# A change to a kernel

A Trainium2 kernel in Tile for eight cores. Each change is traced through the code before it is run; then its result is given, and at the end why.

## The reference

~~~python
import jax, jax.numpy as jnp
from jax import lax
import numpy as np
D_MODEL = 1024
BATCH = 1
SEQ = 1024
DEPTH = 2
D_A = D_MODEL
CONV_W = 3
D_B = D_MODEL
DH_B = 128
G_B = D_B // DH_B
CHUNK = 128
D_C = D_MODEL
DH_C = 64
H_C = D_C // DH_C
QBLK = 128
IN_AB = 4 * D_A + 3 * D_B
IN_C = 4 * D_C
N_EVEN = (DEPTH + 1) // 2
N_ODD = DEPTH // 2
EPS = 1e-6
kernel_name = "hybrid_conv_sgmlp_stickbreak_adaln"
def rms_norm(x, g):
    xf = x.astype(jnp.float32)
    y = xf * lax.rsqrt(jnp.mean(xf * xf, axis=-1, keepdims=True) + EPS)
    return (y * g.astype(jnp.float32)).astype(x.dtype)
def conv_sgmlp_mixer(h, w_in, conv_w, sg_norm, sg_w, sg_b, w_out):
    bsz, s, _ = h.shape
    proj = h @ w_in
    cuts = [D_A, 2 * D_A, 3 * D_A, 4 * D_A, 4 * D_A + D_B, 4 * D_A + 2 * D_B]
    a_b, a_c, a_x, a_z, b_u, b_v, b_z = jnp.split(proj, cuts, axis=-1)
    conv = lax.conv_general_dilated(
        a_c * a_x, conv_w[:, None, :].astype(h.dtype), window_strides=(1,),
        padding=[(CONV_W - 1, 0)], dimension_numbers=('NWC', 'WIO', 'NWC'),
        feature_group_count=D_A)
    y_a = a_b * conv * jax.nn.silu(a_z)
    nc = s // CHUNK
    v = rms_norm(b_v.reshape(bsz, nc, CHUNK, G_B, DH_B), sg_norm)
    mask = jnp.tril(jnp.ones((CHUNK, CHUNK), dtype=bool))
    w_s = jnp.where(mask[None], sg_w, 0.0)
    sgate = jnp.einsum('gts,bcsgd->bctgd', w_s, v) + sg_b.T[:, :, None]
    y_b = b_u * sgate.reshape(bsz, s, D_B) * jax.nn.silu(b_z)
    return jnp.concatenate([y_a, y_b], axis=-1) @ w_out
def stick_breaking_attention(q, k, v):
    bsz, s, h, dh = q.shape
    nb = s // QBLK
    qf = q.astype(jnp.float32) * (dh ** -0.5)
    kf = k.astype(jnp.float32)
    vf = v.astype(jnp.float32)
    q_blocks = qf.reshape(bsz, nb, QBLK, h, dh).transpose(1, 0, 2, 3, 4)
    key_pos = jnp.arange(s)
    def block(args):
        qb, i = args
        qpos = i * QBLK + jnp.arange(QBLK)
        z = jnp.einsum('bthd,bshd->bhts', qb, kf)
        causal = key_pos[None, :] < qpos[:, None]
        log_beta = jax.nn.log_sigmoid(z)
        log_1mb = jnp.where(causal, log_beta - z, 0.0)
        suffix = lax.cumsum(log_1mb, axis=3, reverse=True) - log_1mb
        w = jnp.where(causal, jnp.exp(log_beta + suffix), 0.0)
        return jnp.einsum('bhts,bshd->bthd', w, vf)
    out = lax.map(block, (q_blocks, jnp.arange(nb)))
    return out.transpose(1, 0, 2, 3, 4).reshape(bsz, s, h, dh).astype(q.dtype)
def stick_breaking_mixer(h, w_in, q_norm, k_norm, w_out):
    bsz, s, _ = h.shape
    q, k, v, z = jnp.split(h @ w_in, 4, axis=-1)
    q = rms_norm(q.reshape(bsz, s, H_C, DH_C), q_norm)
    k = rms_norm(k.reshape(bsz, s, H_C, DH_C), k_norm)
    v = v.reshape(bsz, s, H_C, DH_C)
    o = stick_breaking_attention(q, k, v).reshape(bsz, s, D_C)
    return (o * jax.nn.silu(z)) @ w_out
def setup_float32(seed: int = 0) -> dict:
    key = jax.random.key(0)
    ks = jax.random.split(key, 16)
    def nrm(k, shape, scale):
        return jax.random.normal(k, shape, jnp.float32) * scale
    return {
        "x": nrm(ks[0], (BATCH, SEQ, D_MODEL), 1.0),
        "c": nrm(ks[1], (BATCH, D_MODEL), 1.0),
        "ln_g": 1.0 + nrm(ks[2], (DEPTH, D_MODEL), 0.1),
        "ada_w": nrm(ks[3], (DEPTH, D_MODEL, 3 * D_MODEL), D_MODEL ** -0.5),
        "ada_b": nrm(ks[4], (DEPTH, 3 * D_MODEL), 0.1),
        "w_in_ab": nrm(ks[5], (N_EVEN, D_MODEL, IN_AB), D_MODEL ** -0.5),
        "conv_w": nrm(ks[6], (N_EVEN, CONV_W, D_A), CONV_W ** -0.5),
        "sg_norm": 1.0 + nrm(ks[7], (N_EVEN, G_B, DH_B), 0.1),
        "sg_w": nrm(ks[8], (N_EVEN, G_B, CHUNK, CHUNK), CHUNK ** -0.5),
        "sg_b": 1.0 + nrm(ks[9], (N_EVEN, G_B, CHUNK), 0.1),
        "w_out_ab": nrm(ks[10], (N_EVEN, D_A + D_B, D_MODEL), (D_A + D_B) ** -0.5),
        "w_in_c": nrm(ks[11], (N_ODD, D_MODEL, IN_C), D_MODEL ** -0.5),
        "q_norm": 1.0 + nrm(ks[12], (N_ODD, DH_C), 0.1),
        "k_norm": 1.0 + nrm(ks[13], (N_ODD, DH_C), 0.1),
        "w_out_c": nrm(ks[14], (N_ODD, D_C, D_MODEL), D_C ** -0.5),
    }
def reference_float32(x, c, ln_g, ada_w, ada_b, w_in_ab, conv_w, sg_norm, sg_w, sg_b,
              w_out_ab, w_in_c, q_norm, k_norm, w_out_c):
    c_act = jax.nn.silu(c)
    for l in range(DEPTH):
        mod = c_act @ ada_w[l] + ada_b[l]
        shift, scale, gate = jnp.split(mod, 3, axis=-1)
        h = rms_norm(x, ln_g[l]) * (1.0 + scale[:, None, :]) + shift[:, None, :]
        i = l // 2
        if l % 2 == 0:
            out = conv_sgmlp_mixer(h, w_in_ab[i], conv_w[i], sg_norm[i], sg_w[i],
                                   sg_b[i], w_out_ab[i])
        else:
            out = stick_breaking_mixer(h, w_in_c[i], q_norm[i], k_norm[i], w_out_c[i])
        x = x + gate[:, None, :] * out
    return x
_drawn_inputs = setup_float32
def setup_float32(seed=0):
    import zlib
    import numpy as np
    out = dict(_drawn_inputs(seed))
    spreads = {}
    factors = {'q_norm': 5.259, 'k_norm': 4.702}
    for name, (base, spread) in spreads.items():
        noise = np.random.default_rng([zlib.crc32(name.encode()), seed]).standard_normal(out[name].shape)
        drawn = base * np.exp(spread * noise) if base else spread * noise
        out[name] = __import__('jax').numpy.asarray(drawn.astype(out[name].dtype))
    for name, factor in factors.items():
        out[name] = (out[name] * factor).astype(out[name].dtype)
    return out
def setup_inputs():
    return {k: jnp.asarray(v).astype(jnp.bfloat16) for k, v in setup_float32(0).items()}
def reference(**inputs):
    out = reference_float32(**{k: v.astype(jnp.float32) for k, v in inputs.items()})
    return jax.tree.map(lambda v: v.astype(jnp.bfloat16), out)
~~~

## The kernel

This version passes the check below.

~~~python
from concourse import bass, mybir
dt = mybir.dt
AF = mybir.ActivationFunctionType
ALU = mybir.AluOpType
ET = mybir.EngineType
BF, FP = dt.bfloat16, dt.float32
S8 = ("core_a", "core_b", "hbm")
GROUPS = [list(range(8))]
EPS = 1e-6
NEG = -60000.0
D = 1024
HT = 512
OT = 64
LNEXP = "natural_log_exp_and_others"
def input_shard_spec():
    return {
        "ada_w": (None, None, S8),
        "ada_b": (None, S8),
        "conv_w": (None, None, S8),
        "sg_norm": (None, S8, None),
        "sg_w": (None, S8, None, None),
        "sg_b": (None, S8, None),
    }
def kernel(tc, ins, outs):
    nc = tc.nc
    out = outs[0]
    pe, act, dve, pool, sp = nc.tensor, nc.scalar, nc.vector, nc.gpsimd, nc.sync
    x = ins["x"][0]
    def after(i, j, sync=True):
        cls = mybir.DependencyClass.Sync if sync else mybir.DependencyClass.NoSync
        tc.add_manual_dep(i.ins, j.ins.name, mybir.DependencyInfo(cls, mybir.DependencyReason.DATA), reason="order")
    with tc.sbuf_pool(name="sb", bufs=1) as sb, tc.sbuf_pool(name="wk", bufs=3) as wk, tc.psum_pool(
        name="ps", bufs=1
    ) as ps, tc.manual_schedule(engines={ET.PE, ET.Activation, ET.DVE}):
        turn = [0]
        def pair(name, dtype=FP, slot=None):
            if slot is None:
                slot = turn[0] % 3
            turn[0] = slot + 1
            return ps.tile([128, 2, HT], dtype, name=name, tag=f"pp{slot}", bufs=1)
        def obank(name, shape=(128, HT)):
            return ps.tile(list(shape), FP, name=name, tag="o", bufs=1)
        def misc(shape, dtype, name):
            return ps.tile(shape, dtype, name=name, tag="misc", bufs=1)
        def allgather(dst, src, pat, stream, kw="repeat"):
            with tc.collective(replica_groups=GROUPS, shared_outs=[dst], sems=1, stream=stream) as cc:
                (r,) = cc.sems
                inc = cc.remote_dma_broadcast_einops(dst, src, remote_sem=r, **{kw: pat})
                cc.wait_inc(r, inc, acquire=[dst])
        last = [None]
        def load(dst, src, gate=None):
            i = sp.dma_start(out=dst, in_=src)
            if last[0] is not None:
                after(i, last[0], sync=False)
            if gate is not None:
                after(i, gate)
            last[0] = i
            return i
        rows = sb.tile([30, 128], BF, name="rows")
        rows2 = sb.tile([5, 128], BF, name="rows2")
        act.preload_act_table_set("silu_and_others")
        act.dma_start(out=rows[0:8, :], in_=ins["c"][0].rearrange("(k p) -> k p", p=128))
        act.dma_start(out=rows[8:24, :], in_=ins["ln_g"].rearrange("l (k p) -> (l k) p", p=128))
        act.dma_start(out=rows[24:30, :], in_=ins["ada_b"].rearrange("l (k p) -> (l k) p", p=128))
        ada = [sb.tile([128, 8, 384], BF, name="ada0", tag="ada")]
        adav = ins["ada_w"].rearrange("l (k p) c -> l p k c", p=128)
        pid = sp.partition_id()
        xo = sb.tile([128, D], BF, name="xo")
        xov = x.rearrange("(c r i) d -> r c i d", c=4, r=8)[bass.ds(pid, 1)]
        load(xo[:], xov.rearrange("o c i d -> c (o i) d"))
        load(ada[0][:], adav[0])
        w0 = [sb.tile([128, 8, 128], BF, name=f"w0_{j}", tag=f"w0_{j}") for j in range(7)]
        w0v = ins["w_in_ab"][0].rearrange("(k p) (j r c) -> j p k r c", p=128, j=7, r=8)
        w1 = [sb.tile([128, 8, 128], BF, name=f"w1_{j}") for j in range(4)]
        w1v = ins["w_in_c"][0].rearrange("(k p) (j r c) -> j p k r c", p=128, j=4, r=8)
        def load_slice(w, v, j, gate=None):
            return load(w[j][:], v[j][:, :, bass.ds(pid, 1), :].rearrange("p k o c -> p k (o c)"), gate)
        JB, JC, JX, JZ, JU, JV, JG = range(7)
        QJ, KJ, VJ, ZJ = range(4)
        load_slice(w0, w0v, JZ)
        def load_half(n, gate=None):
            t = slice(4 * n, 4 * n + 4)
            load(w0[JG][:, t, :], w0v[JG][:, t, bass.ds(pid, 1), :].rearrange("p k o c -> p k (o c)"), gate)
        load_half(0)
        sgn = sb.tile([128, 128], BF, name="sgn")
        pool.memset(sgn[:], 0.0)
        sgb = sb.tile([128, 128], BF, name="sgb")
        pool.memset(sgb[:], 0.0)
        def const(name, v):
            t = sb.tile([128, 128], BF, name=name)
            pool.memset(t[:], v)
            return t
        ones = const("ones", 1.0)
        ident = sb.tile([128, 128], BF, name="ident")
        pool.affine_select(ident[:], ones[:], [[-1, 128]], ALU.is_equal, 0.0, base=0, channel_multiplier=1)
        mhalf = sb.tile([128, 4], FP, name="mhalf")
        pool.memset(mhalf[:], -0.5)
        epst = sb.tile([128, 1], FP, name="epst")
        pool.memset(epst[:], EPS)
        ssq = wk.tile([128, 2], FP, name="ssq")
        junk = [wk.tile([128, HT], BF, name=f"junk{i}", tag="b1k", bufs=5) for i in range(2)]
        act.activation(junk[0][:], xo[:, 0:HT], AF.Square, accum_out=ssq[:, 0:1])
        pt = misc([128, 30], BF, "pt")
        pe.transpose(pt[:], rows[:], ident[0:30, 0:30])
        wz = sb.tile([128, HT], BF, name="wz")
        dve.memset(wz[:], 0.0)
        warm = pair("warm")
        def warmup(n):
            for i in range(n):
                pe.matmul(warm[:, i % 2, :], ident[:], wz[:], start=True, stop=True)
        warmup(7)
        colv = sb.tile([128, 30], FP, name="colv")
        dve.tensor_copy(colv[:], pt[:])
        cact = sb.tile([128, 8], BF, name="cact")
        act.activation(cact[:], colv[:, 0:8], AF.Silu)
        act.dma_start(out=rows2[0:3, :], in_=ins["conv_w"][0])
        for i, nm in ((3, "q_norm"), (4, "k_norm")):
            for h in range(2):
                act.dma_start(out=rows2[i : i + 1, h * 64 : h * 64 + 64], in_=ins[nm][:, :])
        sgw = sb.tile([128, 128], BF, name="sgw")
        act.dma_start(out=sgw[:], in_=ins["sg_w"][0, 0])
        act.dma_start(out=sgn[0:1, :], in_=ins["sg_norm"][0])
        act.dma_start(out=sgb[0:1, :], in_=ins["sg_b"][0])
        dve.tensor_tensor_reduce(junk[1][:], xo[:, HT:D], xo[:, HT:D], 1.0 / D, EPS, ALU.mult, ALU.add, ssq[:, 1:2])
        ms = wk.tile([128, 1], FP, name="ms")
        dve.scalar_tensor_tensor(ms[:], ssq[:, 0:1], 1.0 / D, ssq[:, 1:2], ALU.mult, ALU.add)
        rs = wk.tile([128, 1], FP, name="rs")
        pool.tensor_tensor(rs[:], ms[:], mhalf[:, 0:1], ALU.pow)
        xhat = wk.tile([128, D], BF, name="xhat", tag="b1k", bufs=5)
        dve.tensor_scalar(xhat[:], xo[:], rs[:], None, ALU.mult)
        px = pair("px", BF)
        pxv = px[:].rearrange("p a b -> p (a b)").rearrange("p (k t) -> p k t", k=8)
        po = pair("po", BF)
        pov = po[:].rearrange("p a b -> p (a b)").rearrange("p (k t) -> p k t", k=8)
        xhT = [sb.tile([128, 8, n], BF, name=f"xhT{h}") for h, n in enumerate((32, 32, OT))]
        def mod_matvec(l):
            pm = misc([128, 3], FP, f"pm{l}") if l == 0 else ps.tile([128, 3], FP, name=f"pm{l}", tag="o", bufs=1)
            for b in range(3):
                for k in range(8):
                    pe.matmul(pm[:, b : b + 1], ada[l][:, k, b * 128 : b * 128 + 128], cact[:, k : k + 1], start=k == 0, stop=k == 7)
            mm = sb.tile([128, 3], FP, name=f"modm{l}")
            i = dve.tensor_tensor(mm[:], pm[:], colv[:, 24 + 3 * l : 27 + 3 * l], ALU.add)
            ma = sb.tile([128, 8, 3], FP, name=f"moda{l}")
            allgather(ma[:], mm[:], "R p f -> S p R f", f"mod{l}")
            return ma, i
        def mod_finish(l, ma):
            mv = sb.tile([128, 24], FP, name=f"modv{l}")
            i = dve.tensor_copy(mv[:], ma[:].rearrange("p r b -> p (r b)"))
            a = sb.tile([128, 8], FP, name=f"a{l}")
            dve.scalar_tensor_tensor(a[:], mv[:, 8:16], 1.0, colv[:, 8 + 8 * l : 16 + 8 * l], ALU.add, ALU.mult)
            return a, mv[:, 0:8], mv[:, 16:24], i
        for k in range(8):
            pe.transpose(pxv[:, k, :], xhat[:, k * 128 : k * 128 + 128], ident[:])
        xq = [sb.tile([128, 8, 8, 32], BF, name=f"xq{c}", tag=("xg0", "xq1")[c]) for c in range(2)]
        xg = {1: sb.tile([128, 8, 8, OT], BF, name="xg1", tag="xg1")}
        for c in range(2):
            if c:
                ma0, mm0 = mod_matvec(0)
            dve.tensor_copy(xhT[c][:], pxv[:, :, 32 * c : 32 * c + 32])
            allgather(xq[c][:], xhT[c][:], "R p k f -> S p R k f", f"xa{c}")
        load_half(1, mm0)
        for k in range(8):
            pe.transpose(pov[:, k, :], xo[:, k * 128 : k * 128 + 128], ident[:])
        xoT = sb.tile([128, 8, 128], BF, name="xoT")
        act.copy(xoT[:], pov)
        a0, shift0, gate0, mv0 = mod_finish(0, ma0)
        warmup(9)
        for j in (JC, JX):
            load_slice(w0, w0v, j, mv0)
        for j in (JV, JB, JU):
            load_slice(w0, w0v, j, mv0)
        hist = [mv0, mv0]
        ada.append(sb.tile([128, 8, 384], BF, name="ada1", tag="ada"))
        def paced(dst, src):
            hist.append(load(dst, src, hist[-2]))
        wo = [sb.tile([128, 8, D], BF, name=f"wo{i}", tag=f"wo{i}") for i in range(2)]
        wov = ins["w_out_ab"][0].rearrange("(b k p) c -> b p k c", p=128, b=2)
        for c in range(2):
            cs = slice(c * HT, c * HT + HT)
            for b in range(2):
                for i in range(2):
                    paced(wo[b][:, 4 * i : 4 * i + 4, cs], wov[b][:, 4 * i : 4 * i + 4, cs])
            if c == 1:
                paced(ada[1][:], adav[1])
        for j in (QJ, KJ):
            hist.append(load_slice(w1, w1v, j, hist[-2]))
        negones = const("negones", -1.0)
        blk = const("blk", 0.0)
        zeros = const("zeros", 0.0)
        big = const("big", 1e38)
        amask = sb.tile([128, 128], BF, name="amask")
        lmask = sb.tile([128, 128], BF, name="lmask")
        wmask = sb.tile([128, 128], BF, name="wmask")
        negtri = sb.tile([128, 128], BF, name="negtri")
        pool.affine_select(negtri[:], negones[:], [[-1, 128]], ALU.is_ge, 0.0, base=0, channel_multiplier=1)
        pool.affine_select(amask[:], zeros[:], [[1, 128]], ALU.is_gt, NEG, base=0, channel_multiplier=-1)
        pool.affine_select(wmask[:], ones[:], [[1, 128]], ALU.is_gt, 0.0, base=0, channel_multiplier=-1)
        pool.affine_select(lmask[:], big[:], [[1, 128]], ALU.is_gt, 0.0, base=0, channel_multiplier=-1)
        pool.memset(blk[0:64, 0:64], 1.0)
        pool.memset(blk[64:128, 64:128], 1.0)
        pc = sb.tile([128, 2 + D], BF, name="pc")
        pool.memset(pc[:, 0:2], 0.0)
        kT = sb.tile([128, D], BF, name="kT")
        vn1 = sb.tile([128, 8, 128], BF, name="vn1")
        vT = sb.tile([128, 1 + D], BF, name="vT")
        pool.memset(vT[:, 0:1], 0.0)
        h0T = [sb.tile([128, 2, 2, HT], BF, name=f"h0T{k}", tag=f"h0T{k}") for k in range(4)]
        def nat(ap):
            return ap.rearrange("p r (c i) -> p c r i", c=2)
        def mod0(dst, src, k, eng=0):
            if eng == 2:
                pool.tensor_scalar(dst, src, a0[:, k : k + 1], shift0[:, k : k + 1], ALU.mult, ALU.add)
                return
            if eng == 1:
                act.activation(dst, src, AF.Identity, bias=shift0[:, k : k + 1], scale=a0[:, k : k + 1])
                return
            dve.tensor_scalar(dst, src, a0[:, k : k + 1], shift0[:, k : k + 1], ALU.mult, ALU.add)
        def modulate_a(c):
            for k in range(8):
                dst = h0T[k // 2][:, k % 2, 0, 256 * c : 256 * c + 256].rearrange("p (r i) -> p r i", r=8)
                mod0(dst, xq[c][:, :, k, :], k, {2: 1, 5: 1, 4: 2, 7: 2}.get(k, 0))
        def modulate_b():
            for k in range(8):
                dst = h0T[k // 2][:, k % 2, 1, :].rearrange("p (c r i) -> p c r i", c=2, r=8)
                mod0(dst, nat(xg[1][:, :, k, :]), k)
        def proj0(h, j, o):
            for k in range(8):
                pe.matmul(o, w0[j][:, k, :], h0T[k // 2][:, k % 2, h, :], start=k == 0, stop=k == 7)
        ym = [sb.tile([128, 8, 2, 2, 32], BF, name=f"ym{h}") for h in range(2)]
        ya = [sb.tile([128, 8, 2, OT], BF, name=f"ya{h}") for h in range(2)]
        def own(ap):
            return ap.rearrange("p (c r i) -> p c r i", c=2, r=8)
        def yview(h, b):
            return ym[h][:, :, b, :, :].rearrange("p r c i -> p c r i")
        def t512(name):
            return wk.tile([128, HT], BF, name=name, tag="t512", bufs=7)
        def gates(h):
            b = pair("zg", slot=(0, 2)[h])
            n = 2 if h == 0 else 1
            for i, j in enumerate((JZ, JG)):
                for c in range(n):
                    t = slice(c * HT // n, (c + 1) * HT // n)
                    for k in range(8):
                        pe.matmul(b[:, i, t], w0[j][:, k, :], h0T[k // 2][:, k % 2, h, t], start=k == 0, stop=k == 7)
            s = wk.tile([128, 2, HT], BF, name="szg", tag="b1k", bufs=5)
            act.activation(s[:], b[:], AF.Silu)
            return s
        def conv(h, s, mid=None):
            b = pair("cx", slot=(2, 1)[h])
            proj0(h, JC, b[:, 0, :])
            proj0(h, JX, b[:, 1, :])
            if mid:
                mid()
            colw = cst["colw"]
            acs = t512("acs")
            act.copy(acs[:], b[:, 0, :])
            t0 = 2 + h * HT
            dve.tensor_tensor(pc[:, t0 : t0 + HT], b[:, 1, :], acs[:], ALU.mult)
            c0 = t512("c0")
            dve.tensor_scalar(c0[:], pc[:, t0 : t0 + HT], colw[:, 2:3], None, ALU.mult)
            c1 = t512("c1")
            dve.scalar_tensor_tensor(c1[:], pc[:, t0 - 1 : t0 - 1 + HT], colw[:, 1:2], c0[:], ALU.mult, ALU.add)
            c2 = t512("c2")
            dve.scalar_tensor_tensor(c2[:], pc[:, t0 - 2 : t0 - 2 + HT], colw[:, 0:1], c1[:], ALU.mult, ALU.add)
            c3 = t512("c3")
            dve.tensor_tensor(c3[:], c2[:], s[:, 0, :], ALU.mult)
            return c3
        def vproj(h):
            b = vmm(h)
            return vpost(b)
        def vmm(h, mid=None):
            b = pair("vs", slot=0)
            for i in range(4):
                if i == 2 and mid:
                    mid()
                for k in range(8):
                    pe.matmul(
                        b[:, 0, i * 128 : i * 128 + 128], h0T[k // 2][:, k % 2, h, i * 128 : i * 128 + 128], w0[JV][:, k, :],
                        start=k == 0, stop=k == 7,
                    )
            return b
        pows = []
        def vpost(b, ln=False):
            vss = wk.tile([128, 4], FP, name="vss")
            for i in range(4):
                vj = wk.tile([128, 128], BF, name="vj")
                act.activation(vj[:], b[:, 0, i * 128 : i * 128 + 128], AF.Square, accum_out=vss[:, i : i + 1])
            if ln:
                vl = wk.tile([128, 4], FP, name="vl")
                act.activation(vl[:], vss[:], AF.Ln, bias=epst[:], scale=1.0 / 128)
                vrs = wk.tile([128, 4], FP, name="vrs")
                act.activation(vrs[:], vl[:], AF.Exp, scale=-0.5)
                return vscale(b, vrs)
            vms = wk.tile([128, 4], FP, name="vms")
            dve.tensor_scalar(vms[:], vss[:], 1.0 / 128, EPS, ALU.mult, ALU.add)
            vrs = wk.tile([128, 4], FP, name="vrs")
            pows.append(pool.tensor_tensor(vrs[:], vms[:], mhalf[:], ALU.pow))
            return vscale(b, vrs)
        def vscale(b, vrs):
            vn = wk.tile([128, HT], BF, name="vn", bufs=2)
            for i in range(4):
                dve.scalar_tensor_tensor(
                    vn[:, i * 128 : i * 128 + 128], b[:, 0, i * 128 : i * 128 + 128], vrs[:, i : i + 1], cst["nbc"][:], ALU.mult, ALU.mult
                )
            return b, vn
        def buproj(h, s, c3):
            b = pair("bu", slot=1)
            proj0(h, JB, b[:, 0, :])
            proj0(h, JU, b[:, 1, :])
            return bupost(h, b[:, 0, :], b[:, 1, :], s, c3)
        def bupost(h, bb, bu, s, c3):
            dve.tensor_tensor(yview(h, 0), own(bb), own(c3[:]), ALU.mult)
            ub = t512("ub")
            dve.tensor_tensor(ub[:], bu, s[:, 1, :], ALU.mult)
            return ub
        def spatial(h, b, vn, ub):
            for i in range(4):
                o = b[:, 1, i * 128 : i * 128 + 128]
                pe.matmul(o, vn[:, i * 128 : i * 128 + 128], cst["wT"][:], start=True, stop=False)
                pe.matmul(o, ones[:], sgb[:], start=False, stop=True)
            dve.tensor_tensor(yview(h, 1), own(b[:, 1, :]), own(ub[:]), ALU.mult)
            allgather(
                ya[h][:].rearrange("p r b i -> p r (b i)"),
                ym[h][:].rearrange("p r b c i -> p r (b c i)"),
                "R p S f -> S p R f",
                f"y{h}",
                kw="rearrange",
            )
        modulate_a(0)
        modulate_a(1)
        sA = gates(0)
        act.copy(xhT[2][:], pxv[:, :, OT:128])
        allgather(xg[1][:], xhT[2][:], "R p k f -> S p R k f", "xa2")
        cst = {}
        def consts():
            pt2 = ps.tile([128, 5], BF, name="pt2", tag="o", bufs=1)
            pe.transpose(pt2[:], rows2[:], ident[0:5, 0:5])
            colw = sb.tile([128, 5], FP, name="colw")
            dve.tensor_copy(colw[:], pt2[:])
            gq = sb.tile([128, 1], FP, name="gq")
            dve.tensor_scalar(gq[:], colw[:, 3:4], 0.125, None, ALU.mult)
            gk = colw[:, 4:5]
            t = turn[0]
            pw = pair("pw", BF, slot=1)[:, 0, 0:128]
            turn[0] = t
            pe.transpose(pw, sgw[:], ident[:])
            wT0 = sb.tile([128, 128], BF, name="wT0")
            dve.tensor_copy(wT0[:], pw)
            wT = sb.tile([128, 128], BF, name="wT")
            pool.affine_select(wT[:], wT0[:], [[1, 128]], ALU.is_ge, 0.0, base=0, channel_multiplier=-1)
            pn = misc([128, 128], FP, "pn")
            pe.matmul(pn[:], ones[:], sgn[:], start=True, stop=True)
            nbc = sb.tile([128, 128], FP, name="nbc")
            dve.tensor_copy(nbc[:], pn[:])
            cst.update(colw=colw, gq=gq, wT=wT, nbc=nbc)
        c3A = conv(0, sA, consts)
        gq, gk = cst["gq"], cst["colw"][:, 4:5]
        bA, vnA = vproj(0)
        modulate_b()
        ubA = buproj(0, sA, c3A)
        spatial(0, bA, vnA, ubA)
        sB = gates(1)
        c3B = conv(1, sB)
        x1T = [sb.tile([128, 8, OT], FP, name=f"x1T{h}") for h in range(2)]
        xgs = [sb.tile([128, 2, 8, 8, 32], BF, name=f"xh{h}", tag=f"xg{h}") for h in range(2)]
        def bc(v):
            return v.unsqueeze(2).broadcast_to([128, 8, OT])
        evac = {}
        def out0(h, between=None):
            sq = wk.tile([128, 8, OT], BF, name="sq", tag="o64", bufs=4)
            for half in range(2):
                if half == 1 and between:
                    between()
                b = obank("o0", (128, 4, OT)) if half == 0 else misc([128, 4, OT], FP, "o0b")
                for ct in range(4):
                    for k in range(16):
                        c = (4 * half + ct) * 128
                        pe.matmul(b[:, ct, :], wo[k // 8][:, k % 8, c : c + 128], ya[h][:, k % 8, k // 8, :], start=k == 0, stop=k == 15)
                hs = slice(4 * half, 4 * half + 4)
                for ct in range(4):
                    c = 4 * half + ct
                    evac[half] = dve.scalar_tensor_tensor(
                        x1T[h][:, c, :], b[:, ct, :], gate0[:, c : c + 1], xoT[:, c, h * OT : h * OT + OT], ALU.mult, ALU.add
                    )
                act.activation(sq[:, hs, :], x1T[h][:, hs, :], AF.Square)
            return sq
        def rstd1(sq):
            pss = misc([128, OT], FP, "pss")
            for ct in range(8):
                pe.matmul(pss[:], ones[:], sq[:, ct, :], start=ct == 0, stop=ct == 7)
            lnm = wk.tile([128, OT], FP, name="lnm", bufs=2)
            act.activation(lnm[:], pss[:], AF.Ln, bias=epst[:], scale=1.0 / D)
            rstd = wk.tile([128, OT], FP, name="rstd", bufs=2)
            act.activation(rstd[:], lnm[:], AF.Exp, scale=-0.5)
            return rstd[:].unsqueeze(1).broadcast_to([128, 8, OT])
        def f64(name):
            return wk.tile([128, 8, OT], FP, name=name, tag="f1k", bufs=4)
        def split1(h, gate):
            hi = wk.tile([128, 8, OT], BF, name="hi", tag="o64", bufs=4)
            after(pool.tensor_copy(hi[:], x1T[h][:]), gate)
            return hi
        def natural1(h, hi, b, eng):
            for cc in range(2):
                for s2 in range(2):
                    for q in range(4):
                        pe.matmul(
                            b[32 * q : 32 * q + 32, cc, s2 * 128 : s2 * 128 + 128], hi[:, 2 * q + s2, 32 * cc : 32 * cc + 32], ident[:],
                            start=True, stop=True,
                        )
            eng(x1n[h][:], b)
        def gate_natural(gate):
            gd = wk.tile([128, 8, 128], BF, name="gd", tag="b1k", bufs=5)
            i = pool.tensor_tensor(
                gd[:], ident[:].unsqueeze(1).broadcast_to([128, 8, 128]), gate1.unsqueeze(2).broadcast_to([128, 8, 128]), ALU.mult
            )
            after(i, gate)
            return gd
        def gate_natural_mm(gd):
            b = obank("gnp", (128, 256))
            for s2 in range(2):
                for q in range(4):
                    pe.matmul(
                        b[32 * q : 32 * q + 32, s2 * 128 : s2 * 128 + 128], ones[:, 0:32], gd[:, 2 * q + s2, :], start=True, stop=True
                    )
            dve.tensor_copy(gnat[:], b[:])
        gnat = sb.tile([128, 256], FP, name="gnat")
        x1n = [sb.tile([128, 2, 256], FP, name=f"x1n{h}") for h in range(2)]
        qT = [sb.tile([128, HT], BF, name=f"qT{h}") for h in range(2)]
        zT = [None, None]
        zsp = [sb.tile([128, HT], FP, name=f"zsp{h}") for h in range(2)]
        def proj1(h, j, o, ks=range(8)):
            for k in ks:
                pe.matmul(own(o), w1[j][:, k, :], xgs[h][:, :, :, k, :], start=k == 0, stop=k == 7)
        def proj1c(h, j, o):
            for c in range(2):
                for k in range(8):
                    pe.matmul(o[:, 256 * c : 256 * c + 256], w1[j][:, k, :], xgs[h][:, c, :, k, :], start=k == 0, stop=k == 7)
        def share1(h, xr, rb, m):
            for c in range(2):
                t = slice(32 * c, 32 * c + 32)
                dve.tensor_tensor(xr[:, :, t], m[:, :, t], rb[:, :, t], ALU.mult)
                if h == 0:
                    dve.tensor_tensor(xr[:, :, t], xr[:, :, t], bc(a1)[:, :, t], ALU.mult)
                h1c = wk.tile([128, 8, 32], BF, name="h1c", bufs=2)
                i = dve.tensor_tensor(h1c[:], xr[:, :, t], bc(shift1)[:, :, t], ALU.add)
                allgather(xgs[h][:, c], h1c[:], "R p k f -> S p R k f", f"xb{h}{c}")
            return i
        def qksquare(b):
            s = wk.tile([128, 2, HT], BF, name="qsq", tag="b1k", bufs=5)
            act.activation(s[:], b[:], AF.Square)
            return s
        def qkstat1(s, r, t, m=None):
            m = misc([128, HT], FP, "qss1")[:] if m is None else m
            pe.matmul(m, blk[:], s[:, t, :], start=True, stop=True)
            act.activation(r[:, t, :], m, AF.Ln, bias=epst[:], scale=1.0 / 64)
            act.activation(r[:, t, :], r[:, t, :], AF.Exp, scale=-0.5)
        def qapply(h, b, r):
            return dve.scalar_tensor_tensor(qT[h][:], b, gq[:], r[:, 0, :], ALU.mult, ALU.mult)
        def kapply(h, b, r):
            return dve.scalar_tensor_tensor(kT[:, h * HT : h * HT + HT], b, gk, r[:, 1, :], ALU.mult, ALU.mult)
        def vcopy(h, b, on_act=False):
            t = 1 + h * HT
            (act.copy if on_act else dve.tensor_copy)(vT[:, t : t + HT], b)
            dv = t512("dv")
            dve.tensor_tensor(dv[:], vT[:, t - 1 : t - 1 + HT], vT[:, t : t + HT], ALU.subtract)
            return dv
        def vtrans(h, dv, t=None):
            t = misc([128, HT], BF, "vtp") if t is None else t
            for i in range(4):
                pe.transpose(t[:, i * 128 : i * 128 + 128], dv[:, i * 128 : i * 128 + 128], ident[:])
            dve.tensor_copy(vn1[:, 4 * h : 4 * h + 4, :], t[:].rearrange("p (i c) -> p i c", c=128))
        Lb, St = {}, {}
        lpair = {}
        def c0f(h, j):
            return max(0, 128 * j - HT * h)
        def score(h, j, slot=None):
            nb = 4 * (h + 1)
            a = c0f(h, j)
            z = pair("z", slot=slot)
            for hd in range(2):
                p = slice(64 * hd, 64 * hd + 64)
                pe.matmul(z[:, hd, a:], kT[p, j * 128 : j * 128 + 128], qT[h][p, a:], start=True, stop=True)
            if j % 2:
                lpair[j // 2] = (
                    sb.tile([128, 2, 2, HT], BF, name=f"la{j}") if h == 0 else sb.tile([128, 2, 2, HT], BF, name=f"lb{j}", tag=f"h0T{j // 2}")
                )
            lb = lpair[j // 2][:, j % 2]
            act.activation(lb[:, :, a:], z[:, :, a:], AF.Softplus)
            if j >= 4 * h:
                d = lb[:, :, a : a + 128]
                dve.tensor_tensor(d, d, lmask[:].unsqueeze(1).broadcast_to([128, 2, 128]), ALU.min)
            Lb[h, j] = lb
            if j < nb - 1:
                b1, b2 = c0f(h, j + 1), min(HT, c0f(h, j + 2))
                up = Lb[h, j + 1]
                if j + 1 == nb - 1:
                    St[h, j] = up
                else:
                    s = sb.tile([128, 2, HT], BF, name=f"s{h}{j}", **(dict(tag=f"w0_{j}") if h else {}))
                    if b2 > b1:
                        dve.tensor_copy(s[:, :, b1:b2], up[:, :, b1:b2])
                    dve.tensor_tensor(s[:, :, b2:], up[:, :, b2:], St[h, j + 1][:, :, b2:], ALU.add)
                    St[h, j] = s
        def zsoft(h, b):
            zT[h] = sb.tile([128, HT], BF, name=f"zT{h}", tag="zT")
            act.activation(zsp[h][:], b, AF.Softplus, scale=-1.0)
            dve.tensor_copy(zT[h][:], b)
        zs, vzs = {}, {}
        def zgate(h):
            sig = t512("sig")
            act.activation(sig[:], zsp[h][:], AF.Exp, scale=-1.0)
            t = wk.tile([128, HT], BF, name="zs", bufs=2)
            dve.tensor_tensor(t[:], zT[h][:], sig[:], ALU.mult)
            zs[h] = t
            a = 256 * h
            vzs[h] = t512("vz")
            dve.tensor_tensor(vzs[h][:, a:HT], vT[:, h * HT + a : h * HT + HT], t[:, a:HT], ALU.mult)
        def weights(h, i, hds, slot=None, defer=False):
            I = 4 * h + i
            nj = I + 1
            q = slice(i * 128, i * 128 + 128)
            g = pair("arg", slot=slot)
            gf = g[:].rearrange("p a b -> p (a b)")
            w = wk.tile([128, 2, HT], BF, name="w", tag="b1k", bufs=5)
            wf = w[:].rearrange("p a b -> p (a b)")
            res = []
            for n, hd in enumerate(hds):
                base = n * HT
                for j in range(nj):
                    o = gf[:, base + j * 128 : base + j * 128 + 128]
                    masked = j == I and (h, i) == (1, 0)
                    pe.matmul(o, negtri[:], Lb[h, j][:, hd, q], start=True, stop=j == I and not masked)
                    if j < I:
                        pe.matmul(o, negones[:], St[h, j][:, hd, q], start=False, stop=True)
                    elif masked:
                        pe.matmul(o, ident[:], amask[:], start=False, stop=True)
                    res.append((hd, j, wf[:, base + j * 128 : base + j * 128 + 128]))
            def finish():
                n = len(hds)
                d = slice(I * 128, nj * 128)
                if n == 2:
                    act.activation(w[:, :, 0 : nj * 128], g[:, :, 0 : nj * 128], AF.Exp)
                    dve.tensor_tensor(w[:, :, d], w[:, :, d], wmask[:].unsqueeze(1).broadcast_to([128, 2, 128]), ALU.mult)
                else:
                    act.activation(wf[:, 0 : nj * 128], gf[:, 0 : nj * 128], AF.Exp)
                    if i > 0:
                        dve.tensor_tensor(wf[:, d], wf[:, d], wmask[:], ALU.mult)
                return h, i, nj, res
            return finish if defer else finish()
        def boundary(o, h, n):
            pe.matmul(o[:, 0:n], ident[:], vT[:, h * HT : h * HT + n], start=True, stop=False, skip_group_check=True)
        def values(o, *sts, fresh=False):
            todo = sorted(((j, hd, w, st[1], st[2]) for st in sts for hd, j, w in st[3]), key=lambda t: t[:2])
            for j, hd, w, i, nj in todo:
                p = slice(64 * hd, 64 * hd + 64)
                pe.matmul(o[p, i * 128 : i * 128 + 128], vn1[:, j, p], w, start=fresh and j == 0, stop=j == nj - 1, skip_group_check=True)
        late = {}
        def load_late(gate):
            late["woc"] = woc = sb.tile([128, 8, D], BF, name="woc", tag="wo0")
            late["fa"] = sb.tile([128, 8 * D], BF, name="fa", tag="wo1")
            v = ins["w_out_c"][0].rearrange("(k p) c -> p k c", p=128)
            for i in range(4):
                hist.append(load(woc[:, 2 * i : 2 * i + 2, :], v[:, 2 * i : 2 * i + 2, :], gate if i < 2 else hist[-2]))
        def exchange(o, h, cs, shift=False):
            n = 32 * len(cs)
            m = sb.tile([128, 8, n], BF, name=f"ozm{cs[0]}")
            g = sb.tile([128, 8, n], BF, name=f"oza{cs[0]}")
            q = slice((cs[0] - 2 * h) * 256, (cs[-1] + 1 - 2 * h) * 256)
            sh = dict(c=len(cs), r=8)
            dve.tensor_tensor(
                m[:].rearrange("p r (c i) -> p c r i", c=len(cs)),
                o[:, q].rearrange("p (c r i) -> p c r i", **sh),
                zs[h][:, q].rearrange("p (c r i) -> p c r i", **sh),
                ALU.mult,
            )
            if shift:
                mv = m[:].rearrange("p r (c i) -> p c r i", c=len(cs))
                dve.tensor_tensor(mv, mv, vzs[h][:, q].rearrange("p (c r i) -> p c r i", **sh), ALU.add)
            allgather(g[:], m[:], "R p S f -> S p R f", f"o{cs[0]}", kw="rearrange")
            return g
        def out1(cs, g, b=None, off=0):
            n = len(cs)
            b = misc([128, n, 256], FP, "o1") if b is None else b
            for cc in range(n):
                for k in range(8):
                    for q in range(4):
                        pe.matmul(
                            b[32 * q : 32 * q + 32, cc, :], g[:, k, 32 * (cc + off) : 32 * (cc + off) + 32], late["woc"][:, k, 256 * q : 256 * q + 256],
                            start=k == 0, stop=k == 7,
                        )
            return b
        def store(cs, fa):
            for i, c in enumerate(cs):
                for q in range(4):
                    (act if q % 2 and c == 2 else sp).dma_start(
                        out=out[0, c * 256 : c * 256 + 256, 256 * q : 256 * q + 256].rearrange("(r i) d -> i r d", i=32),
                        in_=fa[32 * q : 32 * q + 32, :, 256 * i : 256 * i + 256],
                    )
        fins = {}
        def half_mm(g, n, b, ks):
            for k in ks:
                for q in range(4):
                    c = 256 * q + 128 * n
                    pe.matmul(
                        b[32 * q : 32 * q + 32, :], g[:, k, :], late["woc"][:, k, c : c + 128], start=k == 0, stop=k == 7, skip_group_check=True
                    )
        def half(c, g, n, b, ks=range(8)):
            if n == 0:
                fins[c] = wk.tile([128, 256], BF, name="fin", tag="fin", bufs=2)
            f, s = fins[c], slice(128 * n, 128 * n + 128)
            fa = late["fa"][:, c * 2048 : c * 2048 + 2048].rearrange("p (r f) -> p r f", r=8)
            half_mm(g, n, b, ks)
            def tail():
                t = wk.tile([128, 128], FP, name="x2t", tag="x2t", bufs=2)
                dve.tensor_tensor(t[:], b, gnat[:, s], ALU.mult)
                dve.tensor_tensor(f[:, s], t[:], x1n[c // 2][:, c % 2, s], ALU.add)
                allgather(fa[:, :, s], f[:, s], "R p f -> S p R f", f"f{c}{s.start}")
                if n:
                    store((c,), fa)
            return tail
        def emit(cs, b):
            n, h = len(cs), cs[0] // 2
            t = wk.tile([128, n, 256], FP, name="x2t", tag="x2t", bufs=2)
            dve.tensor_tensor(t[:], b, gnat[:].unsqueeze(1).broadcast_to([128, n, 256]), ALU.mult)
            f = wk.tile([128, n, 256], BF, name="fin", tag="fin", bufs=2)
            eng = dve
            c0 = cs[0] - 2 * h
            eng.tensor_tensor(f[:], t[:], x1n[h][:, c0 : c0 + n, :], ALU.add)
            o0 = cs[0] * 2048
            fa = late["fa"][:, o0 : o0 + n * 2048].rearrange("p (r f) -> p r f", r=8)
            fv = f[:].rearrange("p c d -> p (c d)")
            allgather(fa, fv, "R p f -> S p R f", f"f{cs[0]}")
            store(cs, fa)
        ma1 = []
        act.preload_act_table_set(LNEXP)
        sq0 = out0(0)
        rbs, mm1 = [], []
        def late_mod():
            ma, i = mod_matvec(1)
            ma1.append(ma)
            mm1.append(i)
            rbs.append(rstd1(sq0))
        vB = vmm(1, late_mod)
        pb = misc([128, HT], FP, "bB")[:]
        pu = pair("bu", slot=2)[:, 1, :]
        xr = f64("xr")
        m1 = mod_finish(1, ma1[0])
        a1, shift1, gate1 = m1[0][:], m1[1], m1[2]
        share1(0, xr, rbs[0], x1T[0])
        hl0 = split1(0, mm1[0])
        proj0(1, JB, pb)
        proj0(1, JU, pu)
        bB, vnB = vpost(vB, True)
        ubB = bupost(1, pb, pu, sB, c3B)
        spatial(1, bB, vnB, ubB)
        natural1(0, hl0, obank("xnp", (128, 2, 256))[:], act.copy)
        s0, s1, s2 = 1, 2, 0
        bA = pair("qk", slot=s0)
        proj1c(0, QJ, bA[:, 0, :])
        sqA = wk.tile([128, 2, HT], BF, name="qsqA", tag="b1k", bufs=5)
        rA = wk.tile([128, 2, HT], FP, name="qrsA", tag="f1k", bufs=4)
        act.activation(sqA[:, 0, :], bA[:, 0, :], AF.Square)
        mA = pair("qss", slot=s1)
        def qfirst():
            qkstat1(sqA, rA, 0, mA[:, 0, :])
        sq1 = out0(1, qfirst)
        for j in (VJ, ZJ):
            hist.append(load_slice(w1, w1v, j, evac[0]))
        xa = f64("xa")
        dve.tensor_tensor(xa[:], x1T[1][:], bc(a1), ALU.mult)
        gd = gate_natural(evac[0])
        proj1(0, KJ, bA[:, 1, :], range(5))
        rb = rstd1(sq1)
        proj1(0, KJ, bA[:, 1, :], range(5, 8))
        xr = f64("xr")
        gx = share1(1, xr, rb, xa)
        hl = split1(1, gx)
        act.activation(sqA[:, 1, :], bA[:, 1, :], AF.Square)
        vz = pair("vz", slot=s2)[:, 0, :]
        proj1(0, VJ, vz, range(4))
        qkstat1(sqA, rA, 1, mA[:, 1, :])
        act.preload_act_table_set("softplus")
        proj1(0, VJ, vz, range(4, 8))
        qapply(0, bA[:, 0, :], rA)
        load_late(kapply(0, bA[:, 1, :], rA))
        bz = misc([128, HT], FP, "bz")[:]
        proj1(0, ZJ, bz, range(4))
        vt = vcopy(0, vz)
        gate_natural_mm(gd)
        score(0, 3, s1)
        score(0, 2, s0)
        proj1(0, ZJ, bz, range(4, 6))
        score(0, 1, s2)
        proj1(0, ZJ, bz, range(6, 8))
        score(0, 0, s1)
        vtrans(0, vt, pair("vtp", BF, s2)[:, 0, :])
        zsoft(0, bz)
        act.preload_act_table_set(LNEXP)
        bQ = obank("qB")
        proj1c(1, QJ, bQ[:])
        sqB = [wk.tile([128, 1, HT], BF, name=f"qsq{i}", tag="b1k", bufs=5) for i in range(2)]
        rB = wk.tile([128, 2, HT], FP, name="qrsB", tag="f1k", bufs=4)
        act.activation(sqB[0][:, 0, :], bQ[:], AF.Square)
        zgate(0)
        bK = pair("k", slot=s0)
        proj1(1, KJ, bK[:, 0, :], range(4))
        mq = misc([128, HT], FP, "qss1")
        pe.matmul(mq[:], blk[:], sqB[0][:, 0, :], start=True, stop=True)
        act.activation(rB[:, 0, :], mq[:], AF.Ln, bias=epst[:], scale=1.0 / 64)
        act.activation(rB[:, 0, :], rB[:, 0, :], AF.Exp, scale=-0.5)
        proj1(1, KJ, bK[:, 0, :], range(4, 8))
        qapply(1, bQ[:], rB)
        act.activation(sqB[1][:, 0, :], bK[:, 0, :], AF.Square)
        w0_ = weights(0, 0, (0, 1), s1)
        w1_ = weights(0, 1, (0, 1), s2)
        natural1(1, hl, misc([128, 2, 256], FP, "xnp1")[:], dve.tensor_copy)
        pe.matmul(bK[:, 1, :], blk[:], sqB[1][:, 0, :], start=True, stop=True)
        act.activation(rB[:, 1, :], bK[:, 1, :], AF.Ln, bias=epst[:], scale=1.0 / 64)
        act.activation(rB[:, 1, :], rB[:, 1, :], AF.Exp, scale=-0.5)
        kapply(1, bK[:, 0, :], rB)
        w2_ = weights(0, 2, (0, 1), s1)
        w3_ = weights(0, 3, (0, 1), s2)
        act.preload_act_table_set("softplus")
        oA = obank("o0")
        values(oA, w0_, w1_, fresh=True)
        bv = misc([128, HT], FP, "bv")
        proj1(1, VJ, bv[:], range(4))
        values(oA, w2_, w3_, fresh=True)
        gA = exchange(oA, 0, (0, 1), True)
        score(1, 7, s0)
        score(1, 6, s1)
        score(1, 5, s2)
        proj1(1, VJ, bv[:], range(4, 8))
        vt = vcopy(1, bv[:])
        score(1, 4, s0)
        score(1, 3, s1)
        bz = obank("bz")
        proj1(1, ZJ, bz[:], range(3))
        score(1, 2, s2)
        proj1(1, ZJ, bz[:], range(3, 5))
        vtrans(1, vt)
        proj1(1, ZJ, bz[:], range(5, 8))
        zsoft(1, bz[:])
        score(1, 1, s0)
        score(1, 0, s1)
        bo = pair("o1p", slot=s2)
        bs = [out1((c,), gA, bo[:, c : c + 1, 0:256], c) for c in range(2)]
        act.preload_act_table_set(LNEXP)
        for c in range(2):
            emit((c,), bs[c])
        zgate(1)
        st = {}
        for i in (3, 2, 1, 0):
            st[i, 0] = weights(1, i, (0,))
            last1 = weights(1, i, (1,), None, True)
            if i == 3:
                oB = obank("o1")
            else:
                if i == 0:
                    boundary(oB, 1, 256)
                values(oB, st[i + 1, 0], st[i + 1, 1], fresh=i > 0)
            if i == 1:
                gB = exchange(oB, 1, (3,), True)
            st[i, 1] = last1()
        b3 = misc([128, 128], FP, "o3a")[:]
        half_mm(gB, 0, b3, range(4))
        values(oB, st[0, 0], st[0, 1])
        gC = exchange(oB, 1, (2,))
        half(3, gB, 0, b3, range(4, 8))()
        half(3, gB, 1, pair("o3b")[:, 0, 0:128])()
        t0 = half(2, gC, 0, misc([128, 128], FP, "o2a")[:])
        t1 = half(2, gC, 1, obank("o2b", (128, 128))[:])
        t0()
        t1()
~~~

## The check

Each version is built for the chip and then run in the instruction-level simulator with its race detector on. The run must end, and the outputs must be finite and agree with the reference within bounds. A version can fail by a data race, a semaphore race, a deadlock, NaN or inf, wrong values, a read of memory that it has not written, or a refusal by the build. The simulator fills memory that was never written with NaN and refuses most reads of bytes that still belong to an earlier tile. Tile gives a tile its slot at its first write; tiles of one tag take their slots in the order in which the code first writes them, while other ready work may be reordered; a deadlock over slots is found when the kernel is built.

## Change 1, to the kernel above

~~~diff
--- before.py
+++ after.py
@@ -226,12 +226,14 @@
         def proj0(h, j, o):
             for k in range(8):
                 pe.matmul(o, w0[j][:, k, :], h0T[k // 2][:, k % 2, h, :], start=k == 0, stop=k == 7)
-        ym = [sb.tile([128, 8, 2, 2, 32], BF, name=f"ym{h}") for h in range(2)]
-        ya = [sb.tile([128, 8, 2, OT], BF, name=f"ya{h}") for h in range(2)]
+        ym = [[sb.tile([128, 8, 2, 32], BF, name=f"ym{h}{b}") for b in range(2)] for h in range(2)]
+        ya = [[sb.tile([128, 8, OT], BF, name=f"ya{h}{b}") for b in range(2)] for h in range(2)]
         def own(ap):
             return ap.rearrange("p (c r i) -> p c r i", c=2, r=8)
         def yview(h, b):
-            return ym[h][:, :, b, :, :].rearrange("p r c i -> p c r i")
+            return ym[h][b][:].rearrange("p r c i -> p c r i")
+        def yshare(h, b):
+            allgather(ya[h][b][:], ym[h][b][:].rearrange("p r c i -> p r (c i)"), "R p S f -> S p R f", f"y{h}{b}", kw="rearrange")
         def t512(name):
             return wk.tile([128, HT], BF, name=name, tag="t512", bufs=7)
         def gates(h):
@@ -310,6 +312,7 @@
             return bupost(h, b[:, 0, :], b[:, 1, :], s, c3)
         def bupost(h, bb, bu, s, c3):
             dve.tensor_tensor(yview(h, 0), own(bb), own(c3[:]), ALU.mult)
+            yshare(h, 0)
             ub = t512("ub")
             dve.tensor_tensor(ub[:], bu, s[:, 1, :], ALU.mult)
             return ub
@@ -319,13 +322,7 @@
                 pe.matmul(o, vn[:, i * 128 : i * 128 + 128], cst["wT"][:], start=True, stop=False)
                 pe.matmul(o, ones[:], sgb[:], start=False, stop=True)
             dve.tensor_tensor(yview(h, 1), own(b[:, 1, :]), own(ub[:]), ALU.mult)
-            allgather(
-                ya[h][:].rearrange("p r b i -> p r (b i)"),
-                ym[h][:].rearrange("p r b c i -> p r (b c i)"),
-                "R p S f -> S p R f",
-                f"y{h}",
-                kw="rearrange",
-            )
+            yshare(h, 1)
         modulate_a(0)
         modulate_a(1)
         sA = gates(0)
@@ -372,10 +369,14 @@
                 if half == 1 and between:
                     between()
                 b = obank("o0", (128, 4, OT)) if half == 0 else misc([128, 4, OT], FP, "o0b")
-                for ct in range(4):
-                    for k in range(16):
-                        c = (4 * half + ct) * 128
-                        pe.matmul(b[:, ct, :], wo[k // 8][:, k % 8, c : c + 128], ya[h][:, k % 8, k // 8, :], start=k == 0, stop=k == 15)
+                for br in range(2):
+                    for ct in range(4):
+                        for k in range(8):
+                            c = (4 * half + ct) * 128
+                            pe.matmul(
+                                b[:, ct, :], wo[br][:, k, c : c + 128], ya[h][br][:, k, :],
+                                start=br == 0 and ct == 0 and k == 0, stop=br == 1 and k == 7, skip_group_check=True,
+                            )
                 hs = slice(4 * half, 4 * half + 4)
                 for ct in range(4):
                     c = 4 * half + ct
@@ -551,9 +552,12 @@
             pe.matmul(o[:, 0:n], ident[:], vT[:, h * HT : h * HT + n], start=True, stop=False, skip_group_check=True)
         def values(o, *sts, fresh=False):
             todo = sorted(((j, hd, w, st[1], st[2]) for st in sts for hd, j, w in st[3]), key=lambda t: t[:2])
+            opened = set() if fresh else {0, 1}
             for j, hd, w, i, nj in todo:
+                first = hd not in opened
+                opened.add(hd)
                 p = slice(64 * hd, 64 * hd + 64)
-                pe.matmul(o[p, i * 128 : i * 128 + 128], vn1[:, j, p], w, start=fresh and j == 0, stop=j == nj - 1, skip_group_check=True)
+                pe.matmul(o[p, i * 128 : i * 128 + 128], vn1[:, j, p], w, start=first, stop=j == nj - 1, skip_group_check=True)
         late = {}
         def load_late(gate):
             late["woc"] = woc = sb.tile([128, 8, D], BF, name="woc", tag="wo0")
@@ -725,7 +729,7 @@
         values(oA, w0_, w1_, fresh=True)
         bv = misc([128, HT], FP, "bv")
         proj1(1, VJ, bv[:], range(4))
-        values(oA, w2_, w3_, fresh=True)
+        values(oA, w2_, w3_)
         gA = exchange(oA, 0, (0, 1), True)
         score(1, 7, s0)
         score(1, 6, s1)
@@ -758,7 +762,7 @@
             else:
                 if i == 0:
                     boundary(oB, 1, 256)
-                values(oB, st[i + 1, 0], st[i + 1, 1], fresh=i > 0)
+                values(oB, st[i + 1, 0], st[i + 1, 1], fresh=i == 2)
             if i == 1:
                 gB = exchange(oB, 1, (3,), True)
             st[i, 1] = last1()
~~~

### Trace

1. The hunks in order.
   - `ym`, `ya`: one tile per half becomes two per half, one per branch `b`. `yview` indexes `ym[h][b]`, and a new `yshare(h, b)` gathers on stream `y{h}{b}`.
   - `bupost`: `yshare(h, 0)` after the branch-0 product.
   - `spatial`: the single gather becomes `yshare(h, 1)`.
   - `out0`: loops become branch, ct, k. `start` is set only at br 0, ct 0, k 0; `stop` at br 1, k 7. Touches the banks of tags "o" and "misc".
   - `values`: `start` only on the first matmul of each `hd` when `fresh`.
   - Second `values(oA, ...)` loses `fresh`; the `oB` calls are fresh only at `i == 2`.

2. Space and shapes. The old `ym{h}` is 8·2·2·32·2 = 2048 bytes per partition; the new pair is 2·(8·2·32·2) = 2048. Old `ya{h}` is 8·2·64·2 = 2048; the new pair is 2·(8·64·2) = 2048. There is no growth. The names `ym00..ym11` and `ya00..ya11` are distinct and have their own default slots, so no earlier tile owns those bytes under the same tag.

3. Exchange indexing. `yview(h, b)` has shape [128, 2, 8, 32], matching `own(...)` of 512 columns split c=2, r=8, i=32. The source view "p r c i -> p r (c i)" is [128, 8, 64] and contiguous; the destination is [128, 8, 64]. Under "R p S f -> S p R f", rank S receives block S of every rank R at index R. The old gather carried f = (b, c, i) = 128, and its reader took `ya[h][:, k%8, k//8, :]`. The new reader takes `ya[h][br][:, k, :]`: branch br, source rank k, tokens (c, i). The bytes are the same ones. The weight `wo[br][:, k, c:c+128]` equals the old `wo[k // 8][:, k % 8, ...]`. Closed.

4. Is each source complete before it is sent? `yshare(h, 0)` reads all of `ym[h][0]`, written just above by one DVE instruction covering c, r and i. `yshare(h, 1)` follows the DVE product in `spatial`. No later instruction writes either tile, so there is no overwrite under a DMA in flight. Receivers write `ya` tiles that are used once, and `wait_inc(r, inc, acquire=[dst])` guards each separately.

5. Can two gathers now in flight feed one wait? Each has its own stream name and its own `sems=1`. The Trainium skill's DMA page warns that two DMAs in flight sharing a semaphore can fill each other's count; here `y00` and `y01` each take their own `r`. The code already runs `xa0` and `xa1`, or `xb00` and `xb01`, close together in this form. Streams grow by two. How the builder maps stream names to queues is not printed, but no line reuses one of the new names.

6. Could the earlier gather form a cycle? For h=0 the code order is `vproj(0)`, `modulate_b`, `buproj` with y00, then `spatial` with y01. y00 depends on the JB projection and `c3A`, both earlier. For h=1, `vpost(vB, True)` precedes `bupost`, so y10 follows and y11 comes after `spatial`. Every core executes this same order, and neither the `ub` product nor the spatial matmuls need a y gather. `out0(0)` first reads `ya[0][0]`, after both sends of half 0 in code order; `out0(1)` likewise for half 1. Closed.

7. `out0` accumulation. `b` is [128, 4, 64] fp32 = 1024 bytes, inside one bank. First trip br 0, ct 0, k 0: `start` is true with 128 output partitions, so by the Trainium skill's PSUM page it clears the written bits of the whole 2 KiB bank on all four quadrants. Next, ct 0, k 1..7 adds.
   At ct 1, br 0, k 0 there is no start: do stale bits from the bank's previous tile add old data? The clear covered columns 64..127 and nothing has written them since, so this matmul overwrites and sets the bits. ct 2 and 3 go likewise. At br 1 all four ranges have bits set, so k 0..7 adds, ending at ct 3, k 7. Each element receives 16 terms.
   This is the page's own idiom of one `first_mm` with disjoint columns, valid because the groups differ in columns, not only in partitions.

8. Does another matmul clear that bank midway? In `out0(1, qfirst)`, `between` runs before the half-1 tile is written, and it targets `mA`, a `pair` slot. `late_mod` runs inside `vmm`, after `out0(0)` has ended. PE is under `manual_schedule`, and the TensorE page states that matmuls start and complete in program order. `skip_group_check=True` covers the open groups, as it already does in `values`. The DVE evacuation reads each ct after the full loop.

9. `values` on `oA`, first call, fresh. Sorted by (j, hd): j 0, hd 0 gives i=0 with start (clears quadrants 0 and 1 across the bank), then i=1 without start, which overwrites clear columns 128..255. hd 1 does the same on quadrants 2 and 3. j 1 with i=1 adds for each hd. The second call, not fresh, has `opened = {0, 1}`, so nothing starts. Columns 256..511 have clear bits, so i=2 and i=3 overwrite at j 0 and add afterwards.

10. A conflict with the passing code needs resolving: there, i=2 and i=3 both started at j 0. The start of i=3 cleared i=2's bits, so i=2, j 1 overwrote its j 0 term. That suggests the old result was wrong, yet it passes. The lost term is weighted by the stick left after at least 128 keys in block j=1, roughly exp of minus a sum of 128 softplus values. With the scaled q and k norms this is close to zero, so the loss fits within bounds and does not contradict bank-wide clearing. The new code restores the term, and its weight is a finite `Exp` output.

11. `values` on `oB`. At i=2, block 3 is fresh: each hd starts once, clearing the bank in its quadrants, and j 0..7 accumulate in columns 384..511. At i=1, block 2 is not fresh: are columns 256..383 clear? Only block 3 wrote since the start, so yes; j 0 overwrites and j 1..6 add. Then `exchange(oB, 1, (3,), True)` reads columns 256..511, both complete. At i=0, `boundary` starts on 0..255, clearing all bits and writing those columns; the data in 256..511 stays and receives no more matmuls. Block 1 adds onto the boundary, as does block 0 at the end. Tag "o" holds only `oB` in that interval: `bz` was consumed by `zsoft(1, ...)`, and `o2b` comes after `exchange(oB, 1, (2,))`. Closed.

12. Weighing. The riskiest new access is the unstarted first write of ct 1..3 in `out0`, with the similar one in `values` for blocks 2 and 3 of `oA`. It closes by `start=br == 0 and ct == 0 and k == 0` clearing the whole bank before any of them. What remains is unseen builder behaviour over two more collective streams. No fault was traced, so the forecast is a pass.

Verdict before the run: it passes the check (chance of passing: 83 in 100).

### Result

The version passed the check.

## Why change 1 passed

A near version gave wrong values:

~~~text
AssertionError: relative error 6.261771e-01 > 2e-2
assert 0.6261770661921936 < 0.02
~~~

From that version to this one:

~~~diff
--- before.py
+++ after.py
@@ -376,5 +376,5 @@
                             pe.matmul(
                                 b[:, ct, :], wo[br][:, k, c : c + 128], ya[h][br][:, k, :],
-                                start=br == 0 and k == 0, stop=br == 1 and k == 7, skip_group_check=True,
+                                start=br == 0 and ct == 0 and k == 0, stop=br == 1 and k == 7, skip_group_check=True,
                             )
                 hs = slice(4 * half, 4 * half + 4)
@@ -553,7 +553,10 @@
         def values(o, *sts, fresh=False):
             todo = sorted(((j, hd, w, st[1], st[2]) for st in sts for hd, j, w in st[3]), key=lambda t: t[:2])
+            opened = set() if fresh else {0, 1}
             for j, hd, w, i, nj in todo:
+                first = hd not in opened
+                opened.add(hd)
                 p = slice(64 * hd, 64 * hd + 64)
-                pe.matmul(o[p, i * 128 : i * 128 + 128], vn1[:, j, p], w, start=fresh and j == 0, stop=j == nj - 1, skip_group_check=True)
+                pe.matmul(o[p, i * 128 : i * 128 + 128], vn1[:, j, p], w, start=first, stop=j == nj - 1, skip_group_check=True)
         late = {}
         def load_late(gate):
@@ -727,5 +730,5 @@
         bv = misc([128, HT], FP, "bv")
         proj1(1, VJ, bv[:], range(4))
-        values(oA, w2_, w3_, fresh=True)
+        values(oA, w2_, w3_)
         gA = exchange(oA, 0, (0, 1), True)
         score(1, 7, s0)
@@ -760,5 +763,5 @@
                 if i == 0:
                     boundary(oB, 1, 256)
-                values(oB, st[i + 1, 0], st[i + 1, 1], fresh=i > 0)
+                values(oB, st[i + 1, 0], st[i + 1, 1], fresh=i == 2)
             if i == 1:
                 gB = exchange(oB, 1, (3,), True)
~~~

The easiest place to break is `out0`. Four `ct` groups share one bank, and the new loop leaves all four open while `br` 0 runs.

The rule is from the Trainium skill's PSUM page: a matmul with `first_mm` clears the written bits of the whole 2 KiB bank on the quadrants it writes, and leaves the data. A later matmul without it overwrites where the bit is clear.

`start=br == 0 and ct == 0 and k == 0` clears once. `ct` 1, 2 and 3 then find clear bits, overwrite, and set them, so every `br` 1 matmul adds, giving 16 terms per element.

The near version had `start=br == 0 and k == 0`. Each new `ct` cleared its predecessors' bits, so at `br` 1, `k` 0 replaced the branch-0 sum of `ct` 0, 1 and 2; only `ct` 3 kept it. That is 6 of 8 column tiles over both halves, in line with "relative error 6.261771e-01"; the message names no tile. The near version's `values` lines are those of the first kernel, which passes, and its gathers are those of this version, which passes, so the `start` in `out0` is the only difference left to explain it.

The first kernel used `start=k == 0` safely because `k` ran 0 to 15 inside `ct`: each group closed before the next start.

The separate `y{h}{b}` gathers each fill a distinct `ya` tile, and the later reads wait through `acquire=[dst]`.

On a chip. No chip run of this version is shown, and a pass in the simulator leaves that open.

The trace in hindsight. Step 7 decided it: one start, bank-wide clear, disjoint columns, 16 terms.

Step 10 is right that the first kernel lost the `j` 0 term of `i` 2 in `oA`: the start of `i` 3 cleared its bits. That the lost weight is negligible is an estimate, though the first kernel's pass agrees with it. This version restores the term, so it lacks that flaw.

Steps 5 and 12 left open how stream names become queues, which is not printed. The pass settles that for the simulator's build and detector only.

To carry over. When a loop is reordered so that several accumulation groups in one PSUM bank and quadrant are open together, check that only the first matmul issued there has `start`, and that the groups use disjoint columns.
